# A change to a kernel

A Trainium2 kernel in raw Bass. Each change is traced through the code before it is run; then its result is given, and at the end why.

## The inputs

From the reference program:

~~~python
D_MODEL = 1024
BATCH = 1
SEQ = 128
DEPTH = 1
DEC_BATCH = 1
DEC_SEQ = 512
PAST_LEN = 128
GRID_W = 64
MIX_W = D_MODEL
LRU_W = MIX_W // 2
LRU_BLOCKS = 8
LRU_BS = LRU_W // LRU_BLOCKS
LRU_CONV = 4
LRU_PAD_L = 2
LRU_PAD_R = 1
RGLRU_C = 8.0
GLA_W = MIX_W - LRU_W
GLA_HEADS = 4
GLA_DV = GLA_W // GLA_HEADS
GLA_DK = GLA_DV // 2
GLA_QK = GLA_HEADS * GLA_DK
GLA_RANK = 16
GLA_TAU = 16.0
GLA_CHUNK = 64
N_GROUPS = 4
EXP_PER_GROUP = 4
N_EXPERTS = N_GROUPS * EXP_PER_GROUP
TOP_K_IN_GROUP = 2
D_EXPERT = 256
EPS = 1e-6
IN_SIZES = (LRU_W, LRU_W, GLA_QK, GLA_QK, GLA_W, GLA_W, 2 * GLA_RANK)
IN_SPLITS = tuple(int(s) for s in np.cumsum(IN_SIZES)[:-1])
IN_COLS = int(sum(IN_SIZES))
kernel_name = "hybrid_lru_gla_hmoe_diffusion_step"
~~~

The reference program's inputs, by name, type and shape:

~~~text
x_prompt: float32 [1, 128, 1024]
x_sample: float32 [1, 512, 1024]
state_lru: float32 [1, 1, 2, 512]
state_gla: float32 [1, 1, 2, 4, 64, 128]
c: float32 [1, 1024]
c_ctx: float32 [1024]
ada_w: float32 [1, 1024, 6144]
ada_b: float32 [1, 6144]
norm1_g: float32 [1, 1024]
w_in: float32 [1, 1024, 2592]
conv_w: float32 [1, 4, 512]
conv_b: float32 [1, 512]
lru_wr: float32 [1, 2, 8, 64, 64]
lru_br: float32 [1, 2, 512]
lru_wi: float32 [1, 2, 8, 64, 64]
lru_bi: float32 [1, 2, 512]
lru_lam: float32 [1, 2, 512]
gla_wg: float32 [1, 2, 16, 256]
gla_bg: float32 [1, 2, 256]
gla_norm_g: float32 [1, 128]
w_out: float32 [1, 1024, 1024]
norm2_g: float32 [1, 1024]
router_gw: float32 [1, 1024, 4]
router_gb: float32 [1, 4]
router_ew: float32 [1, 1024, 16]
router_eb: float32 [1, 16]
exp_w13: float32 [1, 16, 1024, 512]
exp_w2: float32 [1, 16, 256, 1024]
final_g: float32 [1024]
~~~

## The kernel

This version passes the check below. Parts that the changes do not touch are left out, as marked.

~~~python
from contextlib import ExitStack
import concourse.bass as bass
from concourse import mybir
F32 = mybir.dt.float32
I32 = mybir.dt.int32
U32 = mybir.dt.uint32
ALU = mybir.AluOpType
ACT = mybir.ActivationFunctionType
AX = mybir.AxisListType
P = 128
EPS = 1e-6
GRID_W = 64
CHUNK = 64
RGLRU_C = 8.0
GLA_TAU = 16.0
def hybrid_step(nc, x_prompt, x_sample, state_lru, state_gla, c, c_ctx, ada_w, ada_b, norm1_g, w_in,
# ... lines 17 to 19 left out
    D = x_sample.shape[2]
    NS = x_sample.shape[1]
    NP = x_prompt.shape[1]
    N = NS + NP
    KD = D // P
    NT = N // P
    ST = NS // P
# ... lines 27 to 34 left out
    SC = NS // CHUNK
    NG = router_gw.shape[2]
    NE = router_ew.shape[2]
    EG = NE // NG
    DE = exp_w2.shape[2]
    DC = DE // P
# ... lines 41 to 51 left out
    h2_d = nc.dram_tensor("h2_rows", [N, D], F32).ap()
    xacc_d = nc.dram_tensor("residual_rows", [N, D], F32).ap()
    ctx = ExitStack()
    with ctx:
        def sb(name, shape, dt=F32):
            return ctx.enter_context(nc.sbuf_tensor(name, shape, dt))
# ... lines 58 to 61 left out
        xres = sb("xres", [P, NT, D])
# ... lines 63 to 93 left out
        S = tmp[:, o0:o0 + 4 * NST * DV].rearrange("p (g c v) -> p g c v", g=4, c=NST)
# ... lines 95 to 102 left out
        rows = [[tmp[:, 0:D], tmp[:, D:2 * D], tmp[:, 4 * N:4 * N + D], tmp[:, 4 * N + D:4 * N + 2 * D]],
                [tmp[:, 10 * N:10 * N + D], tmp[:, 10 * N + D:10 * N + 2 * D], qk[:, 0:D], qk[:, D:2 * D]]]
        o0 = 14 * N
        h2 = tmp[:, o0:o0 + 2 * D].rearrange("p (b d) -> p b d", b=2)
        h2T = tmp[:, o0 + 2 * D:o0 + 4 * D].rearrange("p (b k n) -> p b k n", b=2, k=KD)
# ... lines 108 to 119 stand in the diff
        junk = r1[:, :].rearrange("p (t d) -> p t d", t=NT)
        gx = mix_flat[:, DC * D:DC * D + 3 * D].rearrange("p (b d) -> p b d", b=3)
        xgT = tmp[:, 0:2 * D].rearrange("p (b k n) -> p b k n", b=2, k=KD)
        xr = xres[:, 0:3, :]
        ob = xres[:, 3:5, :]
# ... lines 125 to 127 left out
        shared_col = {0: 3, 2: 2 * NG, 3: 3 * NG + 1}
        block_cols = [0, 1, 2, 4, 5, 6, 7, 9, 10, 11, 14, 15, 12]
        load_cols = [0, 3, 1, 2, 4, 5, 6, 7, 9, 8, 10, 11, 14, 13, 15, 12]
        load_slot = [0, 1, 2, 3, 0, 2, 1, 3, 0, 2, 1, 3, 0, 1, 2, 3]
        freed_by = [None] * 4 + [0, 1, 2, 2, 3, 4, 5, 6, 7, 8, 9, 9]
        NB = len(block_cols)
        W1 = 3
        def block_loads(u):
            own, wave = block_cols[u], block_cols[u] // NG
# ... lines 137 to 156 left out
        ident = sb("ident", [P, P])
        ones = sb("ones", [P, P])
        before = sb("before", [P, P])
# ... lines 160 to 171 left out
        def scratch_of(a, b, space="end"):
            lo, hi = spaces[space]
            assert lo + a * b <= hi
            spaces[space][0] += a * b
            return tmp[:, lo:lo + a * b].rearrange("p (a b) -> p a b", a=a)
# ... lines 177 to 190 left out
        gate_sel = scratch_of(2, NT * 2 * NE)
        eid_c = gate_sel.rearrange("p a b -> p (a b)")[:, 0:NOV * NE].rearrange("p (a b) -> p a b", a=NOV)
        gate_sel = gate_sel.rearrange("p a (t h e) -> p a t h e", t=NT, h=2)
        oh_scr = scratch_of(2, NT * NE).rearrange("p a (t e) -> p a t e", t=NT)
        rt2 = scratch_of(6, 2 * NT)
        tok_sum = scratch_of(1, NE)[:, 0, :]
        ov_sel_a = tmp[:, 14 * N:14 * N + 2 * NT * P].rearrange("p (n q) -> p n q", n=2 * NT)
        ov_sel_b = tmp[:, 14 * N + 2 * NT * P:14 * N + 2 * NT * (P + 2 * NOV)].rearrange("p (n q) -> p n q", n=2 * NT)
        rt3 = scratch_of(4, 2 * NT)
        rt = sb("rt", [P, 8, NT])
        xb = rt[:, :, :].rearrange("p a t -> p (a t)")[:, 0:2 * LC].rearrange("p (c s) -> p c s", c=LC)
        numbers = sb("numbers", [P, P])
        tokid = sb("tokid", [P, NT])
        thresholds = sb("thresholds", [P, NT])
        cnt = sb("cnt", [P, 6, NE])
# ... lines 206 to 211 stand in the diff
        prompt = scratch_of(1, NU, "low")[:, 0, :]
        gate_last = scratch_of(2, NU, "low")
        slot_gate, slot_last = gate_last[:, 0, :], gate_last[:, 1, :]
        back_row = sb("back_row", [P, NU], I32)
        out_row = scratch_of(2, NU, "low").bitcast(I32)
        load_key = scratch_of(1, NE, "low")[:, 0, :]
        key_end = scratch_of(1, NG, "low")[:, 0, :]
        in_wave = scratch_of(NW, NE, "low")
        wave_of = scratch_of(1, NE, "low")[:, 0, :]
        cap_of = scratch_of(1, NE, "low")[:, 0, :]
# ... lines 222 to 232 stand in the diff
        turned_keys = [f"kT{g}" for g in range(4)]
        turned_heads = {f"oT{t}": t % 2 for t in range(NT)}
        order = [("xT4", "D"), ("xT5", "A"), ("xT6", "D"), ("xT7", "D"), ("ad2", "A"), ("xT0", "A"), ("aT2", "D"), ("xT1", "A"),
# ... lines 236 to 361 left out
        h2_ready = sem("h2_ready")
        h2_out = [sem(f"h2_out{i}") for i in range(2)]
# ... lines 364 to 384 left out
        tables = sem("tables")
        gates_placed = sem("gates_placed")
        gate_table = sem("gate_table")
        routed = sem("routed")
# ... lines 389 to 391 left out
        e13_in = [sem(f"e13_in{i}") for i in range(4)]
        e2_in = [sem(f"e2_in{i}") for i in range(4)]
        e13_head = sem("e13_head")
        gx_in = [sem(f"gx_in{i}") for i in range(3)]
        x_turned = sem("x_turned")
        first_turned = sem("first_turned")
        first_taken = sem("first_taken")
        x_taken = sem("x_taken")
# ... lines 400 to 407 left out
        ov = {n: sem("ov_" + n) for n in ("tok", "w", "gx", "xT", "xg", "hid", "silu", "act", "aT", "at", "y", "g2", "yg", "z", "sq", "root", "rec", "fin", "out", "made", "sel",
# ... lines 409 to 444 left out
        def _(sp):
# ... lines 446 to 452 left out
            def load_tile(name, i):
                dst = wring[:, slot_of[name], :].rearrange("p (k n) -> p k n", k=KD)
                sp.wait_ge(product_ready, made[tiled[name][0][i]])
                cols = slice(i * P, (i + 1) * P)
                sp.dma_start(dst[:, :, cols], source[name][:, :, cols]).then_inc(tile_in[i], 16)
            for t in range(NT):
                src = x_s[t * P:t * P + P, :] if t < ST else x_p[(t - ST) * P:(t - ST) * P + P, :]
                sp.dma_start(xres[:, t, :], src).then_inc(x_in[t], 16)
# ... lines 461 to 465 left out
            for wn, src in enumerate((lru_wr, lru_wi)):
                for s in range(2):
                    blocks = src[0, s].rearrange("(c h) a b -> h a c b", h=2)
                    for half in range(2):
                        sp.dma_start(lruw[half * LB:(half + 1) * LB, wn, s, :, half * LB:(half + 1) * LB],
                                     blocks[half]).then_inc(lruw_in, 16)
# ... lines 472 to 476 left out
            sp.dma_start(rbias[:, NE:], router_gb.to_broadcast([P, NG])).then_inc(bias_in, 16)
# ... lines 478 to 507 left out
            def load_row(seq, kind):
                i = 4 * seq + kind
                sp.dma_start(rows[seq][kind], rows_d[i * D:(i + 1) * D].rearrange("(a n) -> a n", a=1).to_broadcast([P, D])) \
                    .then_inc(rows_in[seq], 16)
# ... lines 512 to 522 left out
            sp.dma_start(state_lru_new[0, 0].rearrange("s (c n) -> (s c) n", n=P), lfin_t[:, :]).then_inc(outs, 16)
            def expert_of(n):
                c = load_cols[n]
# ... lines 526 to 532 stand in the diff
            for t in range(NT):
                if t == 1:
                    sp.wait_ge(ordered, 1)
# ... lines 536 to 539 left out
                if t == NT - 1:
                    sp.wait_ge(mx_half, NT)
                    load2(1, first[1])
# ... lines 543 to 554 stand in the diff
                sp.wait_ge(h2_out[i], 16 * ((NT - i + 1) // 2))
            load13(3, first[3])
            load2(3, first[3])
            sp.wait_ge(h2_ready, NT)
# ... lines 559 to 570 left out
            sp.wait_ge(moe_done, 1)
            n_over = sp.value_load(eidi[0:1, NOV:NOV + 1], min_val=0, max_val=NOV)
            with sp.If(n_over > 0):
# ... lines 574 to 580 stand in the diff
                    sp.nop()
            sp.wait_ge(outs, 16 * (4 + 1))
        @block.gpsimd
        def _(pool):
            n_chain = [0]
            def link(ins):
                n_chain[0] += 1
                ins.then_inc(pool_chain, 1)
                pool.wait_ge(pool_chain, n_chain[0])
# ... lines 590 to 592 left out
            link(nc.gpsimd.memset(ident[:, :], 0.0))
            nc.gpsimd.affine_select(out=ident[:, :], in_=ident[:, :], compare_op=ALU.not_equal, fill=1.0, base=0,
# ... lines 595 to 607 left out
            link(nc.gpsimd.affine_select(out=mask[:, 1, :], in_=ones[:, :], compare_op=ALU.is_ge, fill=0.0, base=0,
                                         pattern=[[-1, P]], channel_multiplier=1))
            link(nc.gpsimd.memset(mask[0:CHUNK, 0, CHUNK:P], 0.0))
# ... lines 611 to 617 stand in the diff
            link(nc.gpsimd.memset(gd[:, :], 1.0))
            nc.gpsimd.memset(gd[:, :].rearrange("p (c i) -> p c i", i=CHUNK)[:, :, 0:1], 0.0).then_inc(scan_mask, 1)
            pool.wait_ge(lru_done, 2)
# ... lines 621 to 623 left out
            for g in range(4):
                r = 3 * (g % 2)
                last = CHUNK - 1 if g % 2 == 0 else 0
                pool.wait_ge(exps, g + 1)
                nc.gpsimd.tensor_tensor(gt[:, r + 2, :], gt[:, r + 2, :], kk[:, g // 2, :], ALU.mult).then_inc(kd_ready, 1)
                link(nc.gpsimd.tensor_copy(dec[:, g, :], qin[:, g, :].rearrange("p (c i) -> p c i", i=CHUNK)[:, :, last]))
# ... lines 630 to 640 stand in the diff
                e = block_cols[u]
                if u >= 3:
                    pool.wait_ge(back_out[u % 3], 16 * (u // 3))
                if u in (10, 11):
                    pool.wait_ge(back_out[(u - 2) % 3], 16 * ((u - 2) // 3 + 1))
                if u >= 3 + W1:
                    pool.wait_ge(normed, u - 3 - W1 + 1)
                pool.indirect_dma_start(xr[:, u % 3, :], None, xacc_d[:, :], rows_at(slot_tok[:, e:e + 1]),
                                        bounds_check=N - 1, oob_is_err=False).then_inc(xr_in[u % 3], 16)
            def put_back(u):
                e = block_cols[u]
                pool.wait_ge(z_half, 2 * u + 2)
                pool.indirect_dma_start(xacc_d[:, :], rows_at(back_row[:, e:e + 1]), xr[:, u % 3, :], None,
                                        bounds_check=N - 1, oob_is_err=False).then_inc(back_out[u % 3], 16)
            def give_out(u):
                e = block_cols[u]
                pool.wait_ge(normed, u - W1 + 1)
                pool.indirect_dma_start(y_sample[0], rows_at(out_row[:, 0, e:e + 1]), ob[:, u % 2, :], None,
                                        bounds_check=NS - 1, oob_is_err=False).then_inc(rows_done[u % 2], 16)
                pool.indirect_dma_start(y_prompt[0], rows_at(out_row[:, 1, e:e + 1]), ob[:, u % 2, :], None,
                                        bounds_check=NP - 1, oob_is_err=False).then_inc(rows_done[u % 2], 16)
            def all_landed():
                for i in range(3):
                    pool.wait_ge(back_out[i], 16 * ((NB - i + 2) // 3))
                for i in range(2):
                    pool.wait_ge(rows_done[i], 32 * (NB - W1) // 2)
            pool.wait_ge(routed, 1)
            for i in range(2):
                pool.wait_ge(h2_out[i], 16 * ((NT - i + 1) // 2))
            gather(0)
            gather(1)
            gather(2)
# ... lines 673 to 683 stand in the diff
                    pool.wait_ge(decoded, 1)
                if u + 1 < NB:
                    put_back(u)
                if u + 2 < NB:
                    gather_residual(u + 2)
            give_out(NB - 1)
            put_back(NB - 1)
            pool.wait_ge(moe_done, 1)
            n_over = pool.value_load(eidi[0:1, NOV:NOV + 1], min_val=0, max_val=NOV)
            with pool.If(n_over > 0):
                all_landed()
                with pool.Fori(0, NOV) as i:
                    with pool.If(n_over > i):
                        pool.wait_ge(ov["tok"], i + 1)
                        pool.sem_inc(ov_turns, 1)
                        pool.indirect_dma_start(gx[:, 0, :], None, h2_d[:, :], rows_at(ov_idx[:, 0:1]),
                                                bounds_check=N - 1, oob_is_err=False).then_inc(ov["gx"], 16)
                        pool.indirect_dma_start(xr[:, 0, :], None, xacc_d[:, :], rows_at(ov_idx[:, 0:1]),
                                                bounds_check=N - 1, oob_is_err=False).then_inc(ov["gx"], 16)
                        pool.wait_ge(ov["fin"], i + 1)
                        pool.sem_inc(ov_turns, 1)
                        pool.indirect_dma_start(xacc_d[:, :], rows_at(ov_idx[:, 1:2]), xr[:, 0, :], None,
                                                bounds_check=N - 1, oob_is_err=False).then_inc(ov["out"], 16)
                        pool.indirect_dma_start(y_sample[0], rows_at(ov_idx[:, 2:3]), ob[:, 0, :], None,
                                                bounds_check=NS - 1, oob_is_err=False).then_inc(ov["out"], 16)
                        pool.indirect_dma_start(y_prompt[0], rows_at(ov_idx[:, 3:4]), ob[:, 0, :], None,
                                                bounds_check=NP - 1, oob_is_err=False).then_inc(ov["out"], 16)
# ... lines 711 to 715 left out
        def _(act):
            A = nc.scalar.activation
            n_chain = [0]
            def chain(ins):
                n_chain[0] += 1
                ins.then_inc(act_chain, 1)
            def settle():
                act.wait_ge(act_chain, n_chain[0])
# ... lines 724 to 733 left out
            for t in (0, 2, 3, 4):
                act.wait_ge(x_in[t], 16)
                A(junk[:, t, :], xres[:, t, :], ACT.Square, accum_out=st[:, 0, t:t + 1]).then_inc(sums, 1)
# ... lines 737 to 930 left out
            def square(t, half):
                act.wait_ge(x1_half, 2 * t + half + 1)
                cols = slice(512 * half, 512 * half + 512)
# ... lines 934 to 937 left out
            for t in range(NT):
# ... lines 939 to 948 left out
                A(rt[:, 1, t:t + 1], st[:, 3, t:t + 1], ACT.Sqrt, bias=st[:, 0, t:t + 1], scale=1 / D).then_inc(roots, 1)
# ... lines 950 to 952 left out
            A(rt[:, 0, :], rt[:, 7, :], ACT.Exp).then_inc(eexp, 1)
# ... lines 954 to 958 left out
            act.wait_ge(x_turned, 1)
            A(xgT[:, 0, KD // 2:, :].rearrange("p k n -> p (k n)"), ps[:, 0, 512:D], ACT.Copy).then_inc(x_taken, 1)
            silu_of(0)
            def row_roots(u):
                for h in range(2):
                    act.wait_ge(z_half, 2 * u + h + 1)
                    cols = slice(512 * h, 512 * h + 512)
                    A(sq[:, cols], xr[:, u % 3, cols], ACT.Square, accum_out=un[:, h, u:u + 1]).then_inc(z_sum, 1)
                    if h == 0:
                        act.wait_ge(z_sum, 3 * (u - W1) + 1)
                        A(un[:, 2, u:u + 1], un[:, 0, u:u + 1], ACT.Identity, bias=eps[:, 0:1], scale=1 / D).then_inc(z_sum, 1)
                act.wait_ge(z_sum, 3 * (u - W1) + 3)
# ... lines 971 to 991 left out
        def _(pe):
            mm = nc.tensor.matmul
# ... lines 994 to 1044 left out
            for t in range(NT):
                if t == 3:
                    pe.wait_ge(small_in, SMALL + 16)
                    nc.tensor.transpose(ms[:, 0, 0:NSM], sm_in[0:NSM, :], ident[0:NSM, 0:NSM])
                    nc.tensor.transpose(ms[:, 0, P:P + 6 * KD], adab_in, ident[0:6 * KD, 0:6 * KD]).then_inc(smt_ready, 1)
# ... lines 1050 to 1147 left out
            for g in range(4):
# ... lines 1149 to 1157 left out
                for t in range(NT):
                    cols = slice(t * P, (t + 1) * P)
# ... lines 1160 to 1168 left out
                if g == 3:
                    pe.wait_ge(mod_out, 3)
                    nc.tensor.transpose(ms[0:8 * KD, 0, 0:P], A2[:, :, :].rearrange("p a k -> p (a k)"), ident[:, :]).then_inc(rowsT, 1)
                    pe.wait_ge(lfin_ready, 8)
                    nc.tensor.transpose(ms[0:8, 0, P:2 * P], lfin[:, :], ident[:, :]).then_inc(lfinT, 1)
                for name, chunks in ((f"kvA{g}", range(SC)), (f"kvB{g}", range(SC, NC))):
                    dst = start(name)
                    for cn in chunks:
                        half = slice((cn % 2) * CHUNK, (cn % 2 + 1) * CHUNK)
# ... lines 1178 to 1197 left out
            def attend(t):
                dst = start(f"o{t}")
                cols = slice(t * P, (t + 1) * P)
# ... lines 1201 to 1229 left out
            def turn_rows(t, half):
                pe.wait_ge(x1_half, 2 * t + half + 1)
# ... lines 1232 to 1234 left out
                i.then_inc(product_ready if half else turned_half, 1)
# ... lines 1236 to 1252 left out
            def table(t):
                pe.wait_ge(placed, t + 1)
                for n in range(2):
                    i = mm(ms[:, 1, 256:256 + NE], sel_a[:, n, t, :], tok_sel[:, n, t, :], start=(n == 0), stop=(n == 1),
                           skip_group_check=True)
                i.then_inc(tables, 1)
# ... lines 1259 to 1310 left out
            mm(ps[:, 1, 512:512 + NE], ones[:, :], csum[:, NT - 1, :], start=True, stop=True, skip_group_check=True).then_inc(counted, 1)
            table(NT - 1)
            def gates_by_place():
                pe.wait_ge(gates_placed, 1)
                for n in range(2 * NT):
                    i = mm(ps[:, 1, 544:544 + 2 * NE], sel_a[:, n // NT, n % NT, :],
                           gate_sel[:, n // NT, n % NT, :, :].rearrange("p h e -> p (h e)"), start=(n == 0),
                           stop=(n == 2 * NT - 1), skip_group_check=True)
                i.then_inc(gate_table, 1)
            def turn_x(u):
                b = u % 2
                pe.wait_ge(gx_in[u % 3], 16 * (u // 3 + 1))
# ... lines 1323 to 1329 stand in the diff
            def hidden(u, ks):
                b = u % 2
                if u == 0:
                    pe.wait_ge(first_taken, 1)
                else:
                    pe.wait_ge(x_taken, u + 1)
                own, shared = block_loads(u)
                pe.wait_ge(e13_in[load_slot[own]], 16 * (own // 4 + 1))
                if own == 2:
                    pe.wait_ge(e13_head, 16)
                if shared is not None:
                    pe.wait_ge(e13_in[load_slot[shared]], 16 * (shared // 4 + 1))
                if u >= 2:
                    pe.wait_ge(act_ready, u - 1)
                for k in ks:
                    if u == 0 and k == KD // 2:
                        pe.wait_ge(x_taken, 1)
# ... lines 1347 to 1349 left out
                    for r in range(0, P, 32):
                        w = e13[load_slot[own if r < CAP else shared]]
                        i = mm(ms[r:r + 32, b, :], xgT[:, b, k, r:r + 32], w[:, k, :], start=(k == 0), stop=(k == KD - 1),
                               skip_group_check=True)
# ... lines 1354 to 1363 left out
            def output(u):
# ... lines 1365 to 1367 left out
                pe.wait_ge(e2_in[load_slot[own]], 16 * (own // 4 + 1))
                if shared is not None:
                    pe.wait_ge(e2_in[load_slot[shared]], 16 * (shared // 4 + 1))
                for half in range(2):
                    if u:
                        pe.wait_ge(y_taken, 2 * u - 1 + half)
                    cols = slice(half * 512, (half + 1) * 512)
                    for k in range(DC):
                        if shared is None:
                            i = mm(ps[:, 2, cols], aT[:, b, k, :], e2[load_slot[own]][:, k, cols], start=(k == 0), stop=(k == DC - 1))
                            continue
                        for r in range(0, P, 32):
                            w = e2[load_slot[own if r < CAP else shared]]
# ... lines 1381 to 1395 stand in the diff
                output(u)
            pe.wait_ge(moe_done, 1)
            n_over = pe.value_load(eidi[0:1, NOV:NOV + 1], min_val=0, max_val=NOV)
            with pe.If(n_over > 0):
                pe.wait_ge(ov["sel"], 1)
                for n in range(2 * NT):
                    m = mm(ms[:, 1, 0:2 * NOV], ov_sel_a[:, n, :], ov_sel_b[:, n, :], start=(n == 0), stop=(n == 2 * NT - 1))
                m.then_inc(ov["tab"], 1)
                with pe.Fori(0, NOV) as i:
# ... lines 1405 to 1411 stand in the diff
                        for k in range(KD):
                            m = mm(ms[:, 0, :], xgT[:, 0, k, :], e13[0][:, k, :], start=(k == 0), stop=(k == KD - 1))
                        m.then_inc(ov["hid"], 1)
                        pe.wait_ge(ov["act"], i + 1)
                        for k in range(DC):
                            m = nc.tensor.transpose(ps[:, 1, k * P:(k + 1) * P], act_sb[:, 0, :].rearrange("p (n k) -> p k n", k=DC)[:, k, :], ident[:, :])
                        m.then_inc(ov["aT"], 1)
                        pe.wait_ge(ov["at"], i + 1)
                        for half in range(2):
                            for k in range(DC):
                                m = mm(ps[:, 2, half * 512:(half + 1) * 512], aT[:, 0, k, :], e2[0][:, k, half * 512:(half + 1) * 512],
# ... lines 1423 to 1428 left out
        def _(dve):
            V = nc.vector
            tt_, ts_, stt = V.tensor_tensor, V.tensor_scalar, V.scalar_tensor_tensor
            n_chain = [0]
            def chain(ins):
                n_chain[0] += 1
                ins.then_inc(dve_chain, 1)
            def settle():
                dve.wait_ge(dve_chain, n_chain[0])
            def link(ins):
                chain(ins)
                settle()
# ... lines 1441 to 1446 left out
            for t in range(NT):
                dve.wait_ge(x_roots, t + 1)
                link(V.reciprocal(st[:, 1, t:t + 1], st[:, 2, t:t + 1]))
                ts_(xhat[:, t, :], xres[:, t, :], st[:, 1, t:t + 1], None, ALU.mult).then_inc(xhat_ready, 1)
# ... lines 1451 to 1456 left out
                V.tensor_reduce(dst, src, AX.X, ALU.add).then_inc(took["D"], 1)
# ... lines 1458 to 1473 left out
            def take_xT(k):
                src = ready(f"xT{k}")
                ts_(hT[:, k, 0:NS], src[:, 0:NS], A1[:, k, 0:1], None, ALU.mult)
                ts_(hT[:, k, NS:N], src[:, NS:N], A1[:, k, 1:2], None, ALU.mult).then_inc(took["D"], 1)
            def keep_xT(k):
                V.tensor_copy(hT[:, k, :], ready(f"xT{k}")[:, 0:N]).then_inc(took["D"], 1)
# ... lines 1480 to 1504 left out
            ts_(lam[:, 4, :], lam[:, 5, :], -RGLRU_C / 4, None, ALU.mult).then_inc(lam_ready, 1)
# ... lines 1506 to 1527 left out
            def convolve(ch):
# ... lines 1529 to 1542 left out
                stt(xc[:, ch, NS:N], xlp[:, ch, PADS + 3:XLP], cw(3), cacc[:, PADS:M], ALU.mult, ALU.add).then_inc(conv_ready, 1)
# ... lines 1544 to 1633 left out
            def carry(g):
# ... lines 1635 to 1639 left out
                seq = list(range(SC)) if s == 0 else list(range(SC - 1, -1, -1))
# ... lines 1641 to 1653 left out
                stt(sfin[:, g, :], after, dec[:, g, b:b + 1], kv(b, src, SC), ALU.mult, ALU.add).then_inc(took["D"], 1)
# ... lines 1655 to 1704 left out
            for s in range(2):
                link(tt_(rwA[:, s, :, :].rearrange("p k n -> p n k"), rwn,
                         A2[:, 4 * s + 2:4 * s + 3, :].to_broadcast([P, NG + NE, KD]), ALU.mult))
                i = V.tensor_reduce(shifted[:, s, :], rwA[:, s, :, :].rearrange("p k n -> p n k"), AX.X, ALU.add)
                if s == 0:
                    chain(i)
            i.then_inc(shift_terms, 1)
            dve.wait_ge(shift_terms, 1)
            for s in range(2):
                i = tt_(rwA[:, s, :, :].rearrange("p k n -> p n k"), rwn,
                        A2[:, 4 * s + 1:4 * s + 2, :].to_broadcast([P, NG + NE, KD]), ALU.mult)
                if s == 0:
                    chain(i)
            i.then_inc(router_ready, 1)
            def residual(t, half):
                seq = 0 if t < ST else 1
                cols = slice(512 * half, 512 * half + 512)
# ... lines 1722 to 1727 stand in the diff
                    wait_taken(dve, f"mx{t}")
                    if t == 0:
                        gated_o(NT - 1)
                tt_(xres[:, t, cols], xres[:, t, cols], mtmp[:, cols], ALU.add).then_inc(x1_half, 1)
# ... lines 1732 to 1745 stand in the diff
                seq = 0 if t < ST else 1
                dve.wait_ge(logits_ready, t + 1)
                if t == 0:
                    chain(V.memset(lg[:, :, NE + NG:], -3.0e38))
                    chain(V.memset(le8[:, NG:], -3.0e38))
                link(stt(lg[:, t, 0:NE + NG], ms[:, 0, t * (NG + NE):(t + 1) * (NG + NE)], rt[:, 2, t:t + 1], cb[:, seq, :],
# ... lines 1752 to 1756 left out
                link(tt_(r4[:, 2, t, :], numbers[:, 0:NG], at8[:, 0, 0:1].to_broadcast([P, NG]), ALU.is_equal))
                group = r4[:, 2, t, :].rearrange("p (g a) -> p g a", a=1).to_broadcast([P, NG, EG])
                link(tt_(by_group(oh_scr[:, 0, t, :]), by_group(lg[:, t, 0:NE]), group, ALU.mult))
                link(V.tensor_reduce(le8[:, 0:EG], oh_scr[:, 0, t, :].rearrange("p (g e) -> p e g", g=NG), AX.X, ALU.add))
# ... lines 1761 to 1787 left out
            def gather_table(t):
                dve.wait_ge(tables, t + 1)
# ... lines 1790 to 1797 left out
            def name_experts(waves):
                link(tt_(wave_scr[:, waves, :], in_wave[:, waves, :],
                         numbers[:, 0:NE].rearrange("p (a e) -> p a e", a=1).to_broadcast([P, waves.stop - waves.start, NE]), ALU.mult))
                cols = slice(NG * waves.start, NG * waves.stop)
                link(V.tensor_reduce(ordf[:, cols], wave_scr[:, waves, :].rearrange("p w (g e) -> p (w g) e", e=EG), AX.X, ALU.add))
                V.tensor_copy(ordi[:, cols], ordf[:, cols]).then_inc(ordered, 1)
# ... lines 1804 to 1864 left out
            tt_(r4[:, 0, :, :], lg[:, :, NE:NE + NG], top8[:, 0, :, 0:1].to_broadcast([P, NT, NG]), ALU.subtract).then_inc(gready, 1)
            tt_(rt[:, 7, :], top8[:, 1, :, 1], top8[:, 1, :, 0], ALU.subtract).then_inc(eready, 1)
            dve.wait_ge(tables, NT)
            link(stt(tok_table, ms[:, 1, 256:256 + NE], float(N), tok_sum, ALU.add, ALU.add))
            by_wave(tok_rows[:, 0:NG], tok_table, slice(0, 1), wave_scr[:, 0:1, :])
            chain(V.tensor_copy(slot_tok[0:CAP, 0:NG], tok_rows[0:CAP, 0:NG]))
            fill_shared(0, tok_place, tok_row).then_inc(routed, 1)
            later_waves()
            link(tt_(rows[1][3], rows[1][3], rows[0][3], ALU.subtract))
            dve.wait_ge(first_turned, 1)
            V.tensor_copy(xgT[:, 0, 0:KD // 2, :].rearrange("p k n -> p (k n)"), ps[:, 0, 0:512]).then_inc(first_taken, 1)
            by_wave(tok_rows[:, NG:NE], tok_table, slice(1, NW), wave_scr[:, 1:NW, :])
# ... lines 1877 to 1882 stand in the diff
                link(V.tensor_reduce(dst.rearrange("p (i t) -> p i t", i=2), oh_scr[:, :, :, :], AX.X, ALU.add))
            def across(row):
                return row.rearrange("p (a b e) -> p a b e", a=1, b=1).to_broadcast([P, 2, NT, NE])
# ... lines 1886 to 1888 left out
            link(stt(rt3[:, 1, :], rt3[:, 0, :], float(NW), unit, ALU.add, ALU.subtract))
            link(stt(rt3[:, 1, :], over, 0.0, rt3[:, 1, :], ALU.is_ge, ALU.mult))
# ... lines 1891 to 1900 left out
            link(tt_(rt[:, 2, :], rt[:, 2, :], rt[:, 5, :], ALU.mult))
            link(V.reciprocal(rt[:, 6, :], rt[:, 2, :]))
            link(tt_(rt[:, 7, :], rt[:, 6, :], rt[:, 0, :], ALU.mult))
            gates_of = rt[:, 6:8, :].rearrange("p i (t a) -> p i t a", a=1).to_broadcast([P, 2, NT, NE])
            tt_(gate_sel[:, :, :, 0, :], r16[:, 0:2, :, :], gates_of, ALU.mult).then_inc(gates_placed, 1)
            def decode(units, step):
                code, scr = coded[:, 0, units], coded[:, 1, units]
                step(V.tensor_copy(back_row[:, units], code))
                step(ts_(scr, code, float(FIN), -float(FAR), ALU.is_ge, ALU.mult))
                step(stt(out_row[:, 0, units], code, float(FAR - FIN), scr, ALU.add, ALU.add))
                step(ts_(scr, code, float(FIN + NS), -float(FAR), ALU.is_ge, ALU.mult))
                step(stt(out_row[:, 1, units], code, float(FAR - FIN - NS), scr, ALU.add, ALU.add))
                step(ts_(prompt[:, units], slot_tok[:, units], float(NS), None, ALU.is_ge))
            def full_units(dst, src, op, n, scr):
                m = NT
                link(tt_(scr, src.rearrange("p (n a) -> p n a", a=1).to_broadcast([P, n, m]),
# ... lines 1917 to 1927 stand in the diff
            for wave in shared_col:
                link(fill_shared(wave, gate_place, gate_place))
            link(stt(coded[:, 0, 0:NE], slot_last[:, 0:NE], float(FIN), slot_tok[:, 0:NE], ALU.mult, ALU.add))
            def count_units(part):
# ... lines 1932 to 1936 left out
                elif part == 1:
                    pick(base, across(cnt[:, 3, :]))
                    full_units(beyond, over, ALU.is_ge, 2 * NT, th_scr[:, 0:2 * NT, :])
                    link(stt(pos, beyond, -float(P), over, ALU.mult, ALU.add))
                    link(ts_(pos, pos, float(P), None, ALU.add))
                    link(tt_(base, base, beyond, ALU.add))
                    link(stt(unit, beyond, 1.0, base, ALU.min, ALU.mult))
# ... lines 1944 to 1951 left out
            def activate(u):
# ... lines 1953 to 1957 left out
                stt(act_sb[:, b, :], sact[:, b, :], slot_gate[:, e:e + 1], ms[:, b, DE:2 * DE], ALU.mult, ALU.mult).then_inc(act_ready, 1)
            def take_a(u):
# ... lines 1960 to 1963 left out
                V.tensor_copy(aT[:, b, :, :].rearrange("p k n -> p (k n)"), ps[:, 1, 0:DE]).then_inc(a_taken, 1)
# ... lines 1965 to 1969 left out
            def add_rows(u):
                for h in range(2):
                    cols = slice(512 * h, 512 * h + 512)
                    dve.wait_ge(y_done, 2 * u + h + 1)
                    tt_(g2[:, cols], ps[:, 2, cols], g2[:, cols], ALU.mult).then_inc(y_taken, 1)
# ... lines 1975 to 1977 left out
                    tt_(xr[:, u % 3, cols], xr[:, u % 3, cols], g2[:, cols], ALU.add).then_inc(z_half, 1)
            def norm_rows(u):
                dve.wait_ge(z_root, u - W1 + 1)
# ... lines 1981 to 1983 left out
                if u >= W1 + 2:
                    dve.wait_ge(rows_done[u % 2], 32 * ((u - W1) // 2))
                stt(ob[:, u % 2, :], xr[:, u % 3, :], un[:, 4, u:u + 1], fing, ALU.mult, ALU.mult).then_inc(normed, 1)
# ... lines 1987 to 2003 left out
            with dve.If(n_over > 0):
# ... lines 2005 to 2012 left out
                ts_(rt3[:, 3, :], rt3[:, 2, :], float(FIN), None, ALU.mult).then_inc(ov["made"], 1)
# ... lines 2014 to 2033 left out
                for i in range(2):
                    dve.wait_ge(rows_done[i], 32 * (NB - W1) // 2)
                with dve.Fori(0, NOV) as i:
                    with dve.If(n_over > i):
# ... lines 2038 to 2042 left out
                        V.tensor_copy(ov_idx[:, 0:1], slot_tok[:, bass.ds(i + NE, 1)]).then_inc(ov["tok"], 1)
                        dve.wait_ge(ov["tok"], i + 1)
                        stt(g2, rows[1][3], ov_num[:, 1:2], rows[0][3], ALU.mult, ALU.add).then_inc(ov["g2"], 1)
                        dve.wait_ge(ov["xT"], i + 1)
                        V.tensor_copy(xgT[:, 0, :, :].rearrange("p k n -> p (k n)"), ps[:, 0, :]).then_inc(ov["xg"], 1)
                        dve.wait_ge(ov["silu"], i + 1)
                        stt(act_sb[:, 0, :], sact[:, 0, :], ov_num[:, 0:1], ms[:, 0, DE:2 * DE], ALU.mult, ALU.mult).then_inc(ov["act"], 1)
                        dve.wait_ge(ov["aT"], i + 1)
                        V.tensor_copy(aT[:, 0, :, :].rearrange("p k n -> p (k n)"), ps[:, 1, 0:DE]).then_inc(ov["at"], 1)
                        dve.wait_ge(ov["g2"], i + 1)
                        dve.wait_ge(ov["y"], i + 1)
                        tt_(g2, ps[:, 2, :], g2, ALU.mult).then_inc(ov["yg"], 1)
                        dve.wait_ge(ov["yg"], i + 1)
                        dve.wait_ge(ov["gx"], (i + 1) * 32)
# ... lines 2057 to 2060 left out
                        stt(ob[:, 0, :], xr[:, 0, :], un[:, 4, 0:1], fing, ALU.mult, ALU.mult).then_inc(ov["fin"], 1)
# ... lines 2062 to 2086 left out
~~~

## The check

Each version is built for the chip and then run in the instruction-level simulator with its race detector on. The run must end, and the outputs must be finite and agree with the reference within bounds. A version can fail by a data race, a semaphore race, a deadlock, NaN or inf, wrong values, a read of memory that it has not written, or a refusal by the build. The simulator fills memory that was never written with NaN and refuses most reads of bytes that still belong to an earlier tile. The race detector takes semaphore waits and drains, with what follows from them, as order. Queue order serves between TensorE's matmuls and transposes, except in the row-tile case below; on another engine it does not order a compute instruction's write after an earlier compute instruction's read, whatever the distance. It also counts as data races, when nothing orders them, two engines on one PSUM bank and 32-partition quadrant, reads included; two matmuls from different row tiles of one tiling mode into one bank and quadrant; and two Pool instructions in which different Q7 cores both read or both write the same 16 partitions, the cores being counted from each operand's start partition. A wait on an engine's compute instruction covers its earlier compute instructions. Most reads of SBUF or PSUM bytes last written under another tensor's name are refused, padding included.

## Change 1, to the kernel above

~~~diff
--- before.py
+++ after.py
@@ -108,12 +108,16 @@
         mtmp = tmp[:, o0 + 4 * D:o0 + 5 * D]
         e13 = [r1[:, 0:W_WORDS], wring[:, 1, :], wring[:, 2, :], tmp[:, o0:o0 + W_WORDS]]
         e13 = [w.rearrange("p (k f) -> p k f", k=KD) for w in e13]
-        def pairs(w):
-            return w.rearrange("p (c j) f -> p c (j f)", j=2)
         def first_weights(e):
-            return exp_w13[0, bass.ds(e, 1)].rearrange("a (c p j) f -> p (a c) (j f)", p=P, j=2)
-        def step_of(rows, k):
-            return rows.rearrange("p (c n j) -> p c j n", n=P, j=2)[:, k // 2, k % 2, :]
+            return exp_w13[0, bass.ds(e, 1)].rearrange("z (p k) f -> p (z k) f", p=P)
+        QR = P // 32
+        SEG = D // QR
+        def piece_of(rows, i, k):
+            return rows[:, SEG * i + 32 * k:SEG * i + 32 * k + 32]
+        def in_pieces(row, i):
+            return row[:, SEG * i:SEG * i + SEG].rearrange("p (k a) -> p a k", k=KD)
+        def in_order(row, i):
+            return row[:, SEG * i:SEG * i + SEG].rearrange("p (a k) -> p a k", k=KD)
         mix_flat = mixT[:, :, :].rearrange("p k n -> p (k n)")
         e2 = [vtok[:, 0:DC * D], wring[:, 0, 0:DC * D], wring[:, 0, DC * D:2 * DC * D], mix_flat[:, 0:DC * D]]
         e2 = [w.rearrange("p (k f) -> p k f", k=DC) for w in e2]
@@ -206,6 +210,7 @@
         eidf = sb("eidf", [P, NOV + 1])
         eidi = sb("eidi", [P, NOV + 1], I32)
         slot_tok = sb("slot_tok", [P, NU], I32)
+        piece_row = sb("piece_row", [P, QR, NE - NG], I32)
         ordi = sb("ordi", [P, NE], I32)
         FIN, FAR = 1024, 4096
         coded = scratch_of(2, NU, "low")
@@ -222,11 +227,13 @@
         ordf = scratch_of(1, NE, "low")[:, 0, :]
         tok_table = scratch_of(1, NE, "low")[:, 0, :]
         tok_rows = scratch_of(1, NE, "low")[:, 0, :]
+        piece_tok = scratch_of(1, NE - NG)[:, 0, :]
         wave_scr = scratch_of(NW, NE, "low")
         gate_scr = scratch_of(2, NW * NE).rearrange("p h (w e) -> p h w e", w=NW)
         un = scratch_of(5, NE, "mid")
         ov_idx = sb("ov_idx", [P, 4], I32)
-        ov_num = sb("ov_num", [P, 2])
+        ov_num = sb("ov_num", [P, 3])
+        piece_base = ov_num[:, 2:3]
         ps = ctx.enter_context(nc.psum_tensor("ps", [P, 3, 1024], F32))
         ms = ctx.enter_context(nc.psum_tensor("ms", [P, 2, 512], F32))
         aside = {"ad2": 0, "aT2": 1, "ad3": 0, "aT3": 1, "ad0": 0, "ad1": 1, "aT0": 0, "aT1": 1, "adx": 0, "aTx": 1}
@@ -526,7 +533,7 @@
                 return sp.value_load(ordi[0:1, c:c + 1], min_val=0, max_val=NE - 1)
             def load13(n, e):
                 w = first_weights(e)
-                sp.dma_start(pairs(e13[load_slot[n]]), w).then_inc(e13_in[load_slot[n]], 16)
+                sp.dma_start(e13[load_slot[n]], w).then_inc(e13_in[load_slot[n]], 16)
             def load2(n, e):
                 w = exp_w2[0, bass.ds(e, 1)].rearrange("a (p k) f -> p (a k) f", p=P)
                 sp.dma_start(e2[load_slot[n]], w).then_inc(e2_in[load_slot[n]], 16)
@@ -543,12 +550,12 @@
                     load2(2, first[2])
                     wait_taken(sp, "mx4")
                     w = first_weights(first[2])
-                    sp.dma_start(pairs(e13[load_slot[2]])[:, 0:KD // 4, :], w[:, 0:KD // 4, :]).then_inc(e13_head, 16)
+                    sp.dma_start(e13[load_slot[2]][:, 0:KD // 2, :], w[:, 0:KD // 2, :]).then_inc(e13_head, 16)
                 sp.wait_ge(h2_ready, t + 1)
                 sp.dma_start(h2_d[t * P:(t + 1) * P, :], h2[:, t % 2, :]).then_inc(h2_out[t % 2], 16)
                 sp.wait_ge(x1_half, 2 * t + 2)
                 sp.dma_start(xacc_d[t * P:(t + 1) * P, :], xres[:, t, :]).then_inc(x1_out, 16)
-            sp.dma_start(pairs(e13[load_slot[2]])[:, KD // 4:, :], w[:, KD // 4:, :]).then_inc(e13_in[load_slot[2]], 16)
+            sp.dma_start(e13[load_slot[2]][:, KD // 2:, :], w[:, KD // 2:, :]).then_inc(e13_in[load_slot[2]], 16)
             sp.wait_ge(gx_in[0], 16)
             sp.wait_ge(logits_ready, NT)
             for i in range(2):
@@ -574,7 +581,7 @@
                 with sp.Fori(0, NOV) as i:
                     with sp.If(n_over > i):
                         e = sp.value_load(eidi[0:1, bass.ds(i, 1)], min_val=0, max_val=NE - 1)
-                        sp.dma_start(pairs(e13[0]), first_weights(e)).then_inc(ov["w"], 16)
+                        sp.dma_start(e13[0], first_weights(e)).then_inc(ov["w"], 16)
                         sp.dma_start(e2[0], exp_w2[0, bass.ds(e, 1)].rearrange("a (p k) f -> p (a k) f", p=P)).then_inc(ov["w"], 16)
                         sp.wait_ge(ov["out"], (i + 1) * 48)
                         sp.sem_inc(ov_turns, 1)
@@ -611,7 +618,9 @@
             link(nc.gpsimd.memset(mask[CHUNK:P, 1, 0:CHUNK], 0.0))
             nc.gpsimd.iota(numbers[:, :], pattern=[[1, P]], base=0, channel_multiplier=0, allow_small_or_imprecise_dtypes=True)
             nc.gpsimd.iota(thresholds[:, :], pattern=[[P, NT]], base=0, channel_multiplier=0, allow_small_or_imprecise_dtypes=True)
-            nc.gpsimd.memset(slot_tok[:, :], 0)
+            link(nc.gpsimd.memset(slot_tok[:, :], 0))
+            for i in range(QR):
+                link(nc.gpsimd.memset(piece_base[32 * i:32 * i + 32, :], float(QR * N + i)))
             nc.gpsimd.iota(tokid[:, :], pattern=[[P, NT]], base=-N, channel_multiplier=1, allow_small_or_imprecise_dtypes=True) \
                 .then_inc(consts, 1)
             wait_taken(pool, "g3")
@@ -630,11 +639,19 @@
                 nc.gpsimd.tensor_tensor(qin[:, g, :], qin[:, g, :], q[:, g // 2, :], ALU.mult).then_inc(qin_ready, 1)
             def rows_at(col):
                 return bass.IndirectOffsetOnAxis(ap=col.bitcast(U32), axis=0)
+            def gather_pieces(u):
+                b = u % 3
+                if u < 2 * W1:
+                    pool.wait_ge(x_turned, u - 2)
+                else:
+                    pool.wait_ge(x_taken, u - 2)
+                for g in range(QR):
+                    pool.indirect_dma_start(gx[:, b, SEG * g:SEG * g + SEG], None, h2_d.rearrange("n (i f) -> (n i) f", i=QR),
+                                            rows_at(piece_row[:, g, block_cols[u] - NG:block_cols[u] - NG + 1]),
+                                            bounds_check=QR * N - 1, oob_is_err=False).then_inc(gx_in[b], 16)
             def gather(u):
                 b = u % 3
                 e = block_cols[u]
-                if u >= 3:
-                    pool.wait_ge(x_turned, u - 2)
                 pool.indirect_dma_start(gx[:, b, :], None, h2_d[:, :], rows_at(slot_tok[:, e:e + 1]),
                                         bounds_check=N - 1, oob_is_err=False).then_inc(gx_in[b], 16)
             def gather_residual(u):
@@ -673,11 +690,11 @@
             pool.wait_ge(x1_out, 16 * NT)
             gather_residual(0)
             gather_residual(1)
-            pool.wait_ge(routed, 2)
-            gather(3)
+            pool.wait_ge(routed, 4)
+            gather_pieces(3)
             for u in range(NB):
                 if u + 4 < NB:
-                    gather(u + 4)
+                    gather_pieces(u + 4)
                 if u > W1:
                     give_out(u - 1)
                 if u == 0:
@@ -1323,7 +1340,9 @@
                 if u:
                     pe.wait_ge(x_taken, u)
                 for k in range(KD):
-                    i = nc.tensor.transpose(ps[:, 0, k * P:(k + 1) * P], step_of(gx[:, u % 3, :], k), ident[:, :])
+                    for r in range(QR):
+                        i = mm(ps[32 * r:32 * r + 32, 0, k * P:(k + 1) * P], piece_of(gx[:, u % 3, :], r, k), ident[:, :],
+                               start=True, stop=True, skip_group_check=True)
                     if u == 0 and k == KD // 2 - 1:
                         i.then_inc(first_turned, 1)
                 i.then_inc(x_turned, 1)
@@ -1381,15 +1400,23 @@
                             i = mm(ps[r:r + 32, 2, cols], aT[:, b, k, r:r + 32], w[:, k, cols], start=(k == 0), stop=(k == DC - 1),
                                    skip_group_check=True)
                     i.then_inc(y_done, 1)
+            def spread_rows():
+                pe.wait_ge(routed, 3)
+                for g in range(QR):
+                    for r in range(0, P, 32):
+                        i = mm(ps[r:r + 32, 1, 640 + g * (NE - NG):640 + (g + 1) * (NE - NG)], ident[:, 32 * g:32 * g + 32],
+                               piece_tok[:, :], start=True, stop=True, skip_group_check=True)
+                i.then_inc(tables, 1)
             turn_x(0)
             hidden(0, range(KD))
             turn_x(1)
+            spread_rows()
             gates_by_place()
             for u in range(NB):
                 if u + 1 < NB:
                     hidden(u + 1, range(0, KD // 2))
                 turn_a(u)
-                if u + 2 < NB:
+                if u + 2 < W1:
                     turn_x(u + 2)
                 if u + 1 < NB:
                     hidden(u + 1, range(KD // 2, KD))
@@ -1405,7 +1432,9 @@
                     with pe.If(n_over > i):
                         pe.wait_ge(ov["gx"], (i + 1) * 32)
                         for k in range(KD):
-                            m = nc.tensor.transpose(ps[:, 0, k * P:(k + 1) * P], step_of(gx[:, 0, :], k), ident[:, :])
+                            for r in range(QR):
+                                m = mm(ps[32 * r:32 * r + 32, 0, k * P:(k + 1) * P], piece_of(gx[:, 0, :], r, k), ident[:, :],
+                                       start=True, stop=True, skip_group_check=True)
                         m.then_inc(ov["xT"], 1)
                         pe.wait_ge(ov["w"], (i + 1) * 32)
                         pe.wait_ge(ov["xg"], i + 1)
@@ -1722,6 +1751,8 @@
                 if half == 0:
                     dve.wait_ge(rows_in[seq], 16 * 4)
                     dve.wait_ge(mx_half, t + 1)
+                    if t:
+                        dve.wait_ge(h2_ready, t)
                     link(tt_(mtmp[:, cols], product(f"mx{t}")[:, cols], rows[seq][0][:, cols], ALU.mult))
                 else:
                     tt_(mtmp[:, cols], ready(f"mx{t}")[:, cols], rows[seq][0][:, cols], ALU.mult).then_inc(took["D"], 1)
@@ -1732,14 +1763,17 @@
             def scaled_rows(t, half):
                 seq = 0 if t < ST else 1
                 cols = slice(512 * half, 512 * half + 512)
-                if t >= 2 and half == 0:
-                    dve.wait_ge(h2_out[t % 2], 16 * (t // 2))
                 dve.wait_ge(x1_half, 2 * t + half + 1)
-                chain(tt_(h2[:, t % 2, cols], xres[:, t, cols], rows[seq][1][:, cols], ALU.mult))
+                chain(tt_(mtmp[:, cols], xres[:, t, cols], rows[seq][1][:, cols], ALU.mult))
             def normed_rows(t):
                 dve.wait_ge(roots, 1 + t)
                 link(V.reciprocal(rt[:, 2, t:t + 1], rt[:, 1, t:t + 1]))
-                stt(h2[:, t % 2, :], h2[:, t % 2, :], rt[:, 2, t:t + 1], rows[0 if t < ST else 1][2], ALU.mult, ALU.add).then_inc(h2_ready, 1)
+                if t >= 2:
+                    dve.wait_ge(h2_out[t % 2], 16 * (t // 2))
+                for i in range(QR):
+                    n = stt(in_pieces(h2[:, t % 2, :], i), in_order(mtmp, i), rt[:, 2, t:t + 1],
+                            in_order(rows[0 if t < ST else 1][2], i), ALU.mult, ALU.add)
+                n.then_inc(h2_ready, 1)
             def by_group(ap):
                 return ap.rearrange("p (g e) -> p g e", g=NG)
             def choose(t):
@@ -1877,6 +1911,9 @@
             link(V.tensor_copy(slot_tok[:, NG:NE], tok_rows[:, NG:NE]))
             chain(fill_shared(2, tok_place, tok_row))
             fill_shared(3, tok_place, tok_row).then_inc(routed, 1)
+            dve.wait_ge(routed, 2)
+            settle()
+            ts_(piece_tok, slot_tok[:, NG:NE], -float(N), None, ALU.add).then_inc(routed, 1)
             oh = r16[:, 0:2, :, :]
             def pick(dst, what):
                 link(tt_(oh_scr[:, :, :, :], oh, what, ALU.mult))
@@ -1917,11 +1954,19 @@
                          thresholds[:, :].rearrange("p (a m) -> p a m", a=1).to_broadcast([P, n, m]), op))
                 link(V.tensor_reduce(dst, scr, AX.X, ALU.add))
             def take_x(u):
-                dve.wait_ge(x_turned, u + 1)
                 if u >= 2:
                     dve.wait_ge(hid, u - 1)
-                V.tensor_copy(xgT[:, u % 2, :, :].rearrange("p k n -> p (k n)"), ps[:, 0, :]).then_inc(x_taken, 1)
+                if u < W1:
+                    dve.wait_ge(x_turned, u + 1)
+                    V.tensor_copy(xgT[:, u % 2, :, :].rearrange("p k n -> p (k n)"), ps[:, 0, :]).then_inc(x_taken, 1)
+                else:
+                    dve.wait_ge(gx_in[u % 3], 16 * (QR * (u // 3) + 1))
+                    V.transpose(xgT[:, u % 2, :, :].rearrange("p k (g n) -> p g k n", g=QR),
+                                gx[:, u % 3, :].rearrange("p (g k a) -> p g k a", g=QR, k=KD)).then_inc(x_taken, 1)
             take_x(1)
+            dve.wait_ge(tables, NT + 1)
+            ts_(piece_row[:, :, :].rearrange("p g e -> p (g e)"), ps[:, 1, 640:640 + QR * (NE - NG)], float(QR), piece_base[:, 0:1],
+                ALU.mult, ALU.add).then_inc(routed, 1)
             dve.wait_ge(gate_table, 1)
             for n in range(2):
                 by_wave(gate_last[:, n, 0:NE], ps[:, 1, 544 + n * NE:544 + (n + 1) * NE], slice(0, NW), gate_scr[:, n, :, :])
~~~

### Trace

1. The diff, hunk by hunk.
- `first_weights` now puts row `8p+k` at partition p, step k. New helpers, with `QR`=4, `SEG`=256.
- New: `piece_row` [128,4,12] I32, `piece_tok` (12 words of scratch), `piece_base`=`ov_num[:, 2:3]`.
- SP: the `e13` loads lose `pairs`; the head load is k 0:4, the rest 4:8.
- Pool: four memsets of `piece_base`; `gather_pieces` issues four indirect DMAs on `gx_in[b]`; `routed` wait 2→4.
- PE: `turn_x` uses 32-column matmuls, only for u<3; `spread_rows` writes `ps[:,1,640:688]` and increments `tables`; overflow turn changed likewise.
- DVE: `residual` waits `h2_ready`; `scaled_rows` writes `mtmp`; `normed_rows` permutes into `h2`; `piece_tok`, `piece_row`; `take_x` uses `V.transpose` for u≥3.

2. Do layouts agree? Sizes: D=1024, N=640, NT=5, KD=8, NE=16, NG=4, NB=13. `normed_rows` stores feature `256i+8a+k` at position `256i+32k+a`. In `turn_x`, `piece_of(.., r, k)` is [128 tokens, 32], so the output partition `32r+a` holds feature `256r+8a+k = 8(32r+a)+k`. The weight at partition p, step k is row `8p+k`. They match. Each matmul writes its own quadrant and columns with `start=True`; earlier data stays, since the Trainium skill, "PSUM — Partial Sum Buffer", says the first flag clears bits, not data. All use K=128 from partition 0: one row tile.

3. Does the piece path give the same layout? `spread_rows` output partition `r+a`, group g, holds `piece_tok[32g+a]` = token−640, in all four quadrants. `piece_row` = 4·(tok−640) + 2560 + i = 4·tok + i for quadrant i. So `gx[32i+a', b, 256g+32k+a]` is token `32g+a'`, feature `256i+8a+k`. The 32×32 block transpose gives partition `32i+a`, free (g,k,a'), written to `xgT[.., k, 32g+a']`. That is feature `8p+k`, place `32g+a'`: correct. Column index: `block_cols[3:]` runs 4..15, minus 4 gives 0..11, inside 12.

4. Empty places? `tok_table` adds `float(N)` to sums of `tokid` (base −N), so an empty place holds 640. Then `piece_row` = 2560+i > `bounds_check` 2559 and the row is skipped, leaving older `gx` contents under the same tensor. All four pieces of a token are skipped together, so stale values stay in that place's column of `xgT`.

5. `routed` counts. DVE increments: 1 (`fill_shared(0..)`), 2 (`fill_shared(3..)`), 3 (`piece_tok`), 4 (`piece_row`). PE waits 3, Pool waits 4. Before the third, `dve.wait_ge(routed, 2)` and `settle()` order the `slot_tok` writes. `tables` reaches 5 from `table`, 6 from `spread_rows`; DVE waits `NT + 1` = 6. Is there a cycle? PE: `turn_x(1)` needs `x_taken` 1 from ACT and `gx_in[1]` 16; `spread_rows` needs `routed` 3, which DVE gives before `take_x(1)`. DVE then needs `x_turned` 2 and `tables` 6, both reachable. `gates_placed` comes earlier on DVE. No cycle.

6. PSUM bank conflict on `ps[:,1,512:1024]`? PE writes it in `spread_rows`, then in `gates_by_place` (columns 544:576) right after, waiting only `gates_placed`. DVE reads columns 640:688 of that same bank after only `tables` ≥ 6. The order on DVE: `gates_placed` increment, `take_x(1)`, wait `tables` 6, the `piece_row` read, and only then `dve.wait_ge(gate_table, 1)`. The `tables` increment sits on the last `spread_rows` matmul, so it does not cover the ten `gates_by_place` matmuls. PE's `gates_placed` wait is incremented before the DVE read, so it does not order those matmuls after the read. `take_x(1)` waits `x_turned` 2, from before `spread_rows`, and skips the `hid` wait as u<2. So a TensorE write on all 128 partitions and a VectorE read on all 128 partitions share bank 3 (`ps[:,1,512:1024]`, 512 fp32) with no order either way. The same skill page warns that disjoint columns of one bank and quadrant still collide, and the check counts it. This is a data race, present on every schedule.

7. Is `spread_rows` ordered after the earlier DVE reads of `ps[:,1,512:528]` (counts)? Readers of it that precede the third `routed` increment are covered by PE's wait; the lines after it are partly left out.

8. `gx_in` counts. Slot 0: `gather(0)` gives 16, u=3 adds 64 → 80. `take_x(3)` waits 16·(4·1+1)=80; u=6 144; u=12 16·17=272, and slot 0 has 1+4·4=17 DMAs. Slot 1: u=4 80, u=10 208. Can the next batch fill a count? `gather_pieces(6)` waits `x_taken` ≥ 4, which is `take_x(3)` done (ACT gives 1, `take_x(u)` gives u+1). Closed. For u=3,4,5 the wait is `x_turned` 1,2,3, after PE passed `gx_in` 16; `turn_x(2)` still runs at loop u=0 since 2<3. SP also has `sp.wait_ge(gx_in[0], 16)`; whether it precedes `gather_pieces(3)` depends on lines partly left out.

9. `mtmp` reuse. `residual(t,0)` writes it after `h2_ready` ≥ t, covering `normed_rows(t-1)`'s reads. `scaled_rows` writes `mtmp[:, cols]` after `x1_half` ≥ 2t+half+1, the add that read it. `normed_rows` reads after `link(V.reciprocal..)`, which covers the earlier chained writes. The `h2` overwrite keeps its `h2_out` wait: t=2 waits 16, t=4 waits 32. The call order of these functions is left out, so a self-wait on `h2_ready` cannot be tested.

10. Pool memsets of `piece_base`. Each covers 32 partitions at starts 0, 32, 64, 96. Counted from each start partition, cores 0 and 1 write, but on different partitions, and each is linked. The later `iota` increments `consts`, covering them. `slot_tok` I32 into a float `ts_` is converted, exact below 2^24. `ts_` for `piece_row` has one PSUM input and an SBUF pointer scalar; values are exact integers.

11. Waits removed with `turn_x` for u≥3. `hidden(u)` still waits `x_taken` u+1, and `take_x` still waits `hid` u−1 before overwriting `xgT[u%2]`. In the overflow path `gx[:,0]` is regathered after `ov["tok"]`, a later DVE instruction than `take_x(12)`. Whether the builder accepts 4-D fp32 views for `V.transpose` the Trainium skill does not say; it states only 32×32 blocks. The scratch bound for `piece_tok` cannot be formed.

12. Weighing. Layout and counts close. The certain fault is step 6: the `piece_row` read of `ps[:,1,640:688]` against the `gates_by_place` matmuls in the same bank. A build refusal of the transpose or the scratch assert would come earlier, but no printed line shows one. The forecast is a data race by PSUM bank conflict.

Verdict before the run: it fails with a data race (chance of passing: 5 in 100).

### Result

The version failed with a data race.

~~~text
PsumBankConflict: PSUM bank conflict (core 0): DVE READ(ps) and the earlier PE WRITE(ps) both use PSUM bank 3, partitions 0-31, and nothing orders them: the earlier instruction is PE instruction #1108 and engine DVE is only synchronized with PE instructions through #1098.
Prior Instruction I-3026 :  PE Matmult out=[dt.float32@ps_set+1568:[[3072, 128], [1, 32]]] in=[dt.float32@tmp_set+15172:[[15623, 128], [1, 32]], dt.float32@tmp_set+5760:[[15623, 128], [1, 128]]] start_tensor_calc=False stop_tensor_calc=True tile_size=(128, 128) tile_position=(0, 0)  update:S[gate_table]++1
Current Instruction I-4722 : DVE TensorScalarPtr wait:S[tables]>=6 out=[dt.int32@piece_row_set:[[48, 128], [1, 48]]] in=[dt.float32@ps_set+1664:[[3072, 128], [1, 48]], 4, dt.float32@ov_num_set+2:[[3, 128], [1, 1]]] op0=AluOpType.mult reverse0=False op1=AluOpType.add reverse1=False apply_transpose=False is_tensor_scalar_addr=False is_scalar_tensor_tensor=False is_tensor_tensor_scan=False negate_second_output=False  update:S[routed]++1
~~~

## Trying a fix

Step 6 found it: I-4722 is the DVE `piece_row` read of `ps[:,1,640:688]`, released by `tables` ≥ 6, and I-3026 is the final `gates_by_place` matmul updating `gate_table`. Both use bank 3. PE must wait for `routed` 4 before those matmuls.

~~~diff
--- before.py
+++ after.py
@@ -1330,4 +1330,5 @@
             def gates_by_place():
                 pe.wait_ge(gates_placed, 1)
+                pe.wait_ge(routed, 4)
                 for n in range(2 * NT):
                     i = mm(ps[:, 1, 544:544 + 2 * NE], sel_a[:, n // NT, n % NT, :],
~~~

`routed` reaches 4 only when the `piece_row` read completes, so every `gates_by_place` matmul follows it. DVE reaches that read through `x_turned` 2 and `tables` 6, both given by PE before the new wait, and asks for `gate_table` only afterwards, so no cycle forms. Increment 4 is also ordered after PE's earlier wait for 3. The remaining risk is a later fault hidden so far, in the piece gathers, `V.transpose` or left-out lines. A pass is likely. Chance of passing: 84 in 100.

The patched version passed the check.

The run confirms that one wait on `routed` 4 removes the conflict and adds no deadlock; the patched version was not run on a chip. It cures the fault. PE gives up any overlap of `gates_by_place` and its later work with the `piece_row` read. "PE must wait" is too strong: moving that read behind `dve.wait_ge(gate_table, 1)` would order them too, holding back Pool's `gather_pieces(3)` instead.

## Why change 1 failed

Two engines on one bank and quadrant need an order even at disjoint columns. The rule is in the check and in the Trainium skill, "PSUM — Partial Sum Buffer", where such an overlap raises a collision error and corrupts reads on trn2, so a run on a chip would be harmed whenever the two coincide. Before the change, the printed read of the gate columns stood behind the `gate_table` wait.

The trace in hindsight. Step 6 decided it and holds. The run of the failing version got past the build, which settles step 11's doubts on the 4-D `V.transpose` views and the scratch bound. The patched version adds one wait and keeps the rest of the change, so in the simulator its pass also settles the readers of step 7, the `h2_ready` call order of step 9, and the layouts of steps 2 to 4. Step 8's question about SP's `gx_in[0]` wait needs no left-out line: `gather_pieces(3)` waits for `x_turned` 1, which PE gives only after its own wait for `gx_in[0]` 16, so the new increments are ordered after the ones that SP counts, and that is safe wherever SP's wait stands. Steps 7, 8, 9 and 11 rested partly on left-out lines or bounds and said so; the ScalarE increment of `x_taken` that steps 5 and 8 count as the first is printed.

To carry over. When a change parks a new result in free columns of a PSUM tensor, compute its bank (512 fp32 words) and its 32-partition quadrants, and list the other engines' accesses to them, such as the matmuls that follow the increment the new read waits on. Each must be ordered before or after the new access, where one wait may order many, or the result needs another bank or quadrant.
